# A change to a kernel

A Trainium2 kernel in Tile. Each change is traced through the code before it is run; then its result is given, and at the end why.

## The inputs

From the reference program:

~~~python
D_MODEL = 1024
BATCH = 1
SEQ = 1024
DEPTH = 2
DEC_BATCH = 1
DEC_SEQ = 512
PAST_LEN = 128
GRID_W = 64
BLOCK = 128
EPS = 1e-6
ROPE_THETA = 10000.0
A_HEADS = 8
A_KV_HEADS = 2
A_HEAD_DIM = 64
A_GROUP = A_HEADS // A_KV_HEADS
A_WIDTH = A_HEADS * A_HEAD_DIM
A_KV_WIDTH = A_KV_HEADS * A_HEAD_DIM
B_HEADS = 4
B_KEY_DIM = 64
B_VAL_DIM = 128
RET_CHUNK = 128
B_QK_WIDTH = B_HEADS * B_KEY_DIM
B_V_WIDTH = B_HEADS * B_VAL_DIM
C_HEADS = 16
C_KV_HEADS = 2
C_HEAD_DIM = 64
C_GROUP = C_HEADS // C_KV_HEADS
C_WIDTH = C_HEADS * C_HEAD_DIM
C_KV_WIDTH = C_KV_HEADS * C_HEAD_DIM
WINDOW = 128
REL_BUCKETS = 32
REL_MAX_DIST = 128
AB_SPLITS = [A_WIDTH, A_KV_WIDTH, A_KV_WIDTH, A_WIDTH, B_QK_WIDTH, B_QK_WIDTH, B_V_WIDTH, B_V_WIDTH]
AB_IN = sum(AB_SPLITS)
AB_OUT = A_WIDTH + B_V_WIDTH
C_IN = 2 * C_WIDTH + 2 * C_KV_WIDTH
C_OUT = C_WIDTH
N_EVEN = (DEPTH + 1) // 2
N_ODD = DEPTH // 2
kernel_name = 'hybrid_axial_retention_window_encoder'
F32 = jnp.float32
def setup_inputs(seed: int = 0) -> dict:
    key = jax.random.key(seed)
    ks = jax.random.split(key, 12)
    nrm = jax.random.normal
    base_decay = np.log(-np.log(1.0 - 2.0 ** (-5.0 - np.arange(B_HEADS)))).astype(np.float32)
    return {
        'x_prompt': nrm(ks[0], (BATCH, SEQ, D_MODEL), F32),
        'x_sample': nrm(ks[1], (DEC_BATCH, DEC_SEQ, D_MODEL), F32),
        'norm_g': 1.0 + 0.02 * nrm(ks[2], (DEPTH, D_MODEL), F32),
        'w_in_ab': nrm(ks[3], (N_EVEN, D_MODEL, AB_IN), F32) * (D_MODEL ** -0.5),
        'qk_norm_a': 1.0 + 0.02 * nrm(ks[4], (N_EVEN, 2, A_HEAD_DIM), F32),
        'ret_decay': jnp.asarray(base_decay) + 0.05 * nrm(ks[5], (N_EVEN, 2, B_HEADS), F32),
        'w_out_ab': nrm(ks[6], (N_EVEN, AB_OUT, D_MODEL), F32) * (AB_OUT ** -0.5),
        'w_in_c': nrm(ks[7], (N_ODD, D_MODEL, C_IN), F32) * (D_MODEL ** -0.5),
        'sink_c': 0.5 * nrm(ks[8], (N_ODD, C_HEADS), F32),
        'w_out_c': nrm(ks[9], (N_ODD, C_OUT, D_MODEL), F32) * (C_OUT ** -0.5),
        'rel_bias': 0.5 * nrm(ks[10], (REL_BUCKETS, C_HEADS), F32),
        'final_norm': 1.0 + 0.02 * nrm(ks[11], (D_MODEL,), F32),
    }
def setup_inputs(seed=0):
    import zlib
    import numpy as np
    out = dict(_drawn_inputs(seed))
    spreads = {}
    factors = {'norm_g': 3.317, 'qk_norm_a': 8.0, 'sink_c': 64.0, 'final_norm': 8.002}
    for name, (base, spread) in spreads.items():
        noise = np.random.default_rng([zlib.crc32(name.encode()), seed]).standard_normal(out[name].shape)
        drawn = base * np.exp(spread * noise) if base else spread * noise
        out[name] = __import__('jax').numpy.asarray(drawn.astype(out[name].dtype))
    for name, factor in factors.items():
        out[name] = (out[name] * factor).astype(out[name].dtype)
    return out
~~~

## The kernel

This version passes the check below. Parts that the changes do not touch are left out, as marked.

~~~python
import numpy as np
import concourse.bass as bass
import concourse.tile as tile
from concourse import mybir
from concourse.masks import make_identity
from concourse._compat import with_exitstack
F32 = mybir.dt.float32
F32R = mybir.dt.float32r
BF16 = mybir.dt.bfloat16
AF = mybir.ActivationFunctionType
ALU = mybir.AluOpType
AX = mybir.AxisListType
PSUM = bass.MemoryType.PSUM
DRAM = bass.MemoryType.DRAM
P = 128
D = 1024
KT = D // P
NB = 12
SEQS = ((0, 8), (8, 12))
NG = 3
GB = 4
CW = 256
EPS = 1e-6
NEG = -1e30
@with_exitstack
def trunk_kernel(ctx, tc, x, wab, woab, wc, woc, gT, qkg, ret, sink, relb, fng,
                 ropeA, ropeB, dist, kdist, qdist, onehot, wmask, out):
    nc = tc.nc
    dma = nc.sync.dma_start
    const = ctx.enter_context(tc.tile_pool(name="const", bufs=1))
    xp = ctx.enter_context(tc.tile_pool(name="xp", bufs=1))
    wp = ctx.enter_context(tc.tile_pool(name="wp", bufs=1))
    st = ctx.enter_context(tc.tile_pool(name="st", bufs=1))
# ... lines 34 to 40 stand in the diff
        return t if n is None else t[:, :n]
    def ps_s(name):
        return pp.tile([P, 1024], F32, tag="s", name=name, bufs=2)
    def ps_t(name):
        return pp.tile([P, 512], F32, tag="tr", name=name, bufs=2)
    def ps_p(name):
        return pp.tile([P, 512], F32, tag="pj", name=name, bufs=2)
    def small(name, n, bufs=2):
        return st.tile([P, n], F32, tag=name, name=name, bufs=bufs)
    def mm(ps, lhsT, rhs, start, stop):
# ... lines 51 to 60 stand in the diff
        nc.gpsimd.tensor_scalar(o, i, s, 1.0, ALU.mult, ALU.mult)
    def split(hi, lo, src, scale):
        if scale is None:
            nc.scalar.activation(hi, src, AF.Copy)
            nc.vector.tensor_tensor(lo, src, hi.bitcast(F32), ALU.subtract)
        else:
            nc.scalar.activation(hi, src, AF.Copy, scale=scale)
            nc.vector.scalar_tensor_tensor(lo, src, scale, hi.bitcast(F32), ALU.mult, ALU.subtract)
    X = {}
    def split_x(src, k, t, scale):
        for s in "hl":
            X[s, k, t] = xp.tile([P, 512], F32R, tag=f"x{s}{k}{t}", name=f"x{s}{k}{t}")
        split(X["h", k, t], X["l", k, t], src, scale)
    def load_w(arr, c, tag):
        ts = []
        for i in range(KT // 2):
            raw = wp.tile([P, 2 * CW], F32, tag="wraw", name="wraw", bufs=2)
            dma(out=raw, in_=arr[c, :, 2 * i:2 * i + 2, :].rearrange("p k n -> p (k n)"))
            w = wp.tile([P, 2, 2 * CW], F32R, tag=tag, name=tag, bufs=4)
            nc.gpsimd.tensor_scalar(w[:, 0, :], raw, 1.0, 1.0, ALU.mult, ALU.mult)
            nc.gpsimd.tensor_tensor(w[:, 1, :], raw, w[:, 0, :].bitcast(F32), ALU.subtract)
            ts.append(w)
        def get(s, k, a=0, n=CW):
            o = (k % 2) * CW + a
            return ts[k // 2][:, s, o:o + n]
        return get
    def proj_tm(ps, w, b):
        t, o = b // GB, (b % GB) * P
        for k in range(KT):
            xh, xl = X["h", k, t][:, o:o + P], X["l", k, t][:, o:o + P]
            mm(ps, xh, w(0, k), k == 0, False)
            mm(ps, xh, w(1, k), False, False)
            mm(ps, xl, w(0, k), False, k == KT - 1)
    def proj_pair(w, b, name):
        ps = ps_p(name)
# ... lines 96 to 109 stand in the diff
        return ss
    def block_rstd(halves):
# ... lines 112 to 118 stand in the diff
            for j in range(GB):
                transpose(ps[:, j * P:(j + 1) * P], blocks[j][k // 4][:, (k % 4) * P:(k % 4 + 1) * P])
            split_x(ps, k, t, g_sb[:, layer * KT + k:layer * KT + k + 1])
    def load_block(src, name):
        hs = []
        for i in range(2):
            h = buf("E", f"{name}{i}")
# ... lines 126 to 152 stand in the diff
            dma(out=o, in_=od[k][t])
            g = buf("H", "mg")
            dma(out=g, in_=gd[k][t])
            m = buf("H", "mm")
            nc.gpsimd.tensor_tensor(m, o, g, ALU.mult)
            split_x(m, k, t, 0.5)
        x1 = [load_block(res(t * GB + j), "xr") for j in range(GB)]
        for c in range(4):
            w = load_w(warr, c, "wg" if c % 2 else "w")
            for j in range(0, GB, 2):
                ps = proj_pair(w, t * GB + j, "pso")
                for i in range(2):
                    sl = x1[j + i][c // 2][:, (c % 2) * CW:(c % 2 + 1) * CW]
                    nc.vector.tensor_tensor(sl, ps[:, i * CW:(i + 1) * CW], sl, ALU.add)
        finish(t, x1)
    def scratch(name):
        return [[dr.tile([P, 512], F32, name=f"{name}{k}{t}")[:] for t in range(NG)] for k in range(KT)]
    o_ab, g_ab, o_c, g_c = scratch("oab"), scratch("gab"), scratch("oc"), scratch("gc")
    x1_d = [dr.tile([P, D], F32, name=f"x1d{b}")[:] for b in range(NB)]
    q_d = [[dr.tile([P, 512], F32, name=f"qd{g}_{b}")[:] for b in range(NB)] for g in range(2)]
    brow_d = dr.tile([16, 512], F32, name="browd")[:]
    btab_d = dr.tile([16, P, 512], F32, name="btabd")[:]
    sp_d = {(n, i): dr.tile([P, 1024 if i == 0 else 512], F32, name=f"sp{n}{i}")[:]
# ... lines 176 to 182 stand in the diff
    kdec = const.tile([P, 8], F32, name="kdec")
    cdec = const.tile([P, 8], F32, name="cdec")
    sink_s = const.tile([P, 16], F32, name="sink_s")
    def start_group(t):
        blocks = [load_block(x[t * GB + j], "xb") for j in range(GB)]
        if t == 0:
            dma(out=g_sb, in_=gT)
        for hs in blocks:
            r = block_rstd(hs)
            for h in hs:
                scale_pool(h, h, r)
        to_x(blocks, t, 0)
    w_next = load_w(wab, 0, "wg")
    start_group(0)
# ... lines 197 to 203 stand in the diff
    nc.scalar.activation(cdec, lg, AF.Exp, scale=float(P))
    dma(out=sink_s, in_=bcast(sink, 16))
    ropeb = buf("S4", "ropeb").rearrange("p (f b d) -> p f b d", f=2, b=8)
    dma(out=ropeb, in_=ropeB)
    dist_s = buf("T", "dist_s", 256).rearrange("p (a i) -> p a i", a=2)
    dma(out=dist_s, in_=dist)
    qd_s = buf("T", "qd_s", 256).rearrange("p (a i) -> p a i", a=2)
    dma(out=qd_s, in_=qdist)
    mrel = buf("S2", "mrel").rearrange("p (h i) -> p h i", h=4)
    qdec = buf("S4", "qdec").rearrange("p (h a i) -> p h a i", h=4, a=2)
    for h in range(4):
        nc.vector.tensor_scalar(mrel[:, h], dist_s[:, 0], lg[:, h:h + 1], None, ALU.mult)
        nc.vector.scalar_tensor_tensor(mrel[:, h], dist_s[:, 1], lg[:, 4 + h:5 + h], mrel[:, h], ALU.mult, ALU.add)
        nc.scalar.activation(mrel[:, h], mrel[:, h], AF.Exp)
        for i in range(2):
            nc.scalar.activation(qdec[:, h, i], qd_s[:, i], AF.Exp, scale=lg[:, 4 * i + h:4 * i + h + 1])
    start_group(1)
# ... lines 221 to 227 stand in the diff
    pb = ps_p("pb")
    mm(pb[:16], rb[:32], oh[:32], True, True)
    nc.vector.tensor_tensor(wm[:16], pb[:16], wm[:16], ALU.add)
    dma(out=brow_d, in_=wm[:16])
    dma(out=btab_d, in_=bass.AP(brow_d.tensor, brow_d.offset, [[512, 16], [0, P], [1, 512]]))
    def v4(t):
        return t.rearrange("p (b i) -> p b i", b=GB)
    def retention(h, w, b0, b1):
        n = b1 - b0
        stt = buf("S4" if n == 8 else "S2", "stt").rearrange("p (b e) -> p b e", e=P)
        nc.gpsimd.memset(stt[0:64, 0, :], 0.0)
        nc.gpsimd.memset(stt[64:128, n - 1, :], 0.0)
        kv = ps_s("kv").rearrange("p (b e) -> p b e", e=P)
        parts = list(range(0, n, GB))
        tiles = []
        for i0 in parts:
            zs = []
            ta, tb = v4(buf("T", "ta")), v4(buf("T", "tb"))
            for j in range(0, GB, 2):
                ps = proj_pair(w, b0 + i0 + j, "psb")
                z = buf("E", "z")
                nc.scalar.activation(z, ps, AF.Copy)
                z = z.rearrange("p (b d) -> p b d", b=2)
                zs.append(z)
                cosb, sinb = (ropeb[:, f, i0 + j:i0 + j + 2, :] for f in range(2))
                for i in range(2):
                    zi = z[:, :, i * 64:(i + 1) * 64]
                    nc.vector.tensor_tensor(ta[:, j:j + 2, i * 64:i * 64 + 64], zi, cosb, ALU.mult)
                    for f in range(2):
                        nc.gpsimd.tensor_tensor(
                            tb[:, j:j + 2, i * 64 + f * 32:i * 64 + f * 32 + 32], zi[:, :, (1 - f) * 32:(2 - f) * 32],
                            sinb[:, :, f * 32:f * 32 + 32], ALU.mult)
            vs = [zs[j // 2][:, j % 2, 128:256] for j in range(GB)]
            qk = v4(buf("Q", "qk"))
            nc.vector.tensor_tensor(qk, ta, tb, ALU.add)
            kfb = v4(buf("Q", "kfb"))
            for i in range(2):
                nc.vector.tensor_scalar(kfb[:, :, i * 64:i * 64 + 64], qk[:, :, 64:128],
                                        kdec[:, 4 * i + h:4 * i + h + 1], 0.125, ALU.mult, ALU.mult)
            pt = v4(ps_t("ptq"))
            for j in range(GB):
                transpose(pt[:, j, :], qk[:, j, :])
            qT, kT = v4(buf("H", "qT"))[:64], v4(buf("H", "kT"))[:64]
            nc.scalar.activation(qT, pt[0:64], AF.Copy)
            nc.scalar.activation(kT, pt[64:128], AF.Copy)
            qfb = v4(buf("Q", "qfb"))
            for i in range(2):
                nc.vector.tensor_tensor(qfb[64 * i:64 * i + 64], qT,
                                        qdec[:64, h, i, :].unsqueeze(1).to_broadcast([64, GB, P]), ALU.mult)
            pss = v4(ps_t("pss"))
            for j in range(GB):
                mm(kv[:, i0 + j, :], kfb[:, j, :], vs[j], True, True)
                mm(pss[:, j, :], kT[:, j, :], qT[:, j, :], True, True)
            sT = v4(buf("E", "sT"))
            nc.vector.scalar_tensor_tensor(sT, pss, 0.125, mrel[:, h].unsqueeze(1).to_broadcast([P, GB, P]),
                                           ALU.mult, ALU.mult)
            tiles.append((vs, qfb, sT))
        for i in range(n - 1):
            nc.vector.scalar_tensor_tensor(stt[0:64, i + 1, :], stt[0:64, i, :], cdec[0:64, h:h + 1],
                                           kv[0:64, i, :], ALU.mult, ALU.add)
            j = n - 1 - i
            nc.vector.scalar_tensor_tensor(stt[64:128, j - 1, :], stt[64:128, j, :], cdec[64:128, 4 + h:5 + h],
                                           kv[64:128, j, :], ALU.mult, ALU.add)
        for i0, (vs, qfb, sT) in zip(parts, tiles):
            po = ps_t("po")
            pov = v4(po)
            for j in range(GB):
                mm(pov[:, j, :], sT[:, j, :], vs[j], True, False)
# ... lines 296 to 304 stand in the diff
            for j in range(GB):
                transpose(v4(pt)[:, j, :], on[:, j, :])
            oT = buf("H", "oT")
            nc.scalar.activation(oT, pt, AF.Copy)
            dma(out=o_ab[4 + h][(b0 + i0) // GB], in_=oT)
    for h in range(4):
        w = w_next
        w_next = load_w(wab, h + 1, "wg" if h % 2 else "w")
        for (b0, b1) in SEQS:
            retention(h, w, b0, b1)
    ropes = buf("S4", "ropes").rearrange("p (f b d) -> p f b d", f=2, b=8)
    dma(out=ropes, in_=ropeA)
    qkg_s = buf("S2", "qkg_s", 256).rearrange("p (a f d) -> p a f d", a=2, f=2)
    dma(out=qkg_s.rearrange("p a f d -> p (a f d)"), in_=bcast(qkg, 256))
    nc.vector.tensor_scalar(qkg_s[:, 0], qkg_s[:, 0], 0.125, None, ALU.mult)
    rq, rk = (buf("S4", n).rearrange("p (f b d) -> p f b d", f=2, b=8) for n in ("rq", "rk"))
    for i, r_ in enumerate((rq, rk)):
        for f in range(2):
            nc.vector.tensor_tensor(r_[:, f], ropes[:, f],
                                    qkg_s[:, i, f, :].unsqueeze(1).to_broadcast([P, 8, 64]), ALU.mult)
# ... lines 325 to 333 stand in the diff
            nc.gpsimd.tensor_tensor(
                tb[:, :, :, f * 32:f * 32 + 32], z[:, :, :, (1 - f) * 32:(2 - f) * 32],
                sinb[:, :, f * 32:f * 32 + 32].unsqueeze(2).to_broadcast([P, 2, nh, 32]), ALU.mult)
        nc.vector.tensor_tensor(z, z, cosb.unsqueeze(2).to_broadcast([P, 2, nh, 64]), ALU.mult)
        for j in range(2):
            for o in outs(j):
                nc.vector.tensor_tensor(o, z[:, j], tb[:, j], ALU.add)
    def seq_tiles(dt, *names):
        return [[buf("S4", n + "0", None, dt), buf("S2", n + "1", None, dt)] for n in names]
    def at(pair, b):
        return pair[0][:, b * P:(b + 1) * P] if b < 8 else pair[1][:, (b - 8) * P:(b - 7) * P]
    def group(pair, t):
        return pair[0][:, t * 512:(t + 1) * 512] if t < 2 else pair[1]
    def spill(pair, name):
        for i in range(2):
            dma(out=sp_d[name, i], in_=pair[i].bitcast(F32))
    def unspill(pair, name, i):
        nc.gpsimd.dma_start(out=pair[i], in_=sp_d[name, i])
    wkv = w_next
    kv_raw = []
    wq0 = load_w(wab, 5, "w")
    for p in range(NB // 2):
        b = 2 * p
        ps = proj_pair(wkv, b, "pskv").rearrange("p (b c) -> p b c", b=2)
        kr = buf("E", "kr")
        z = buf("E", "zk", 256)
        zv = kr[:, 256:512].rearrange("p (b d) -> p b d", b=2)
        krv = kr[:, 0:256].rearrange("p (b h d) -> p b h d", b=2, h=2)
        nc.scalar.activation(z.rearrange("p (b d) -> p b d", b=2), ps[:, :, 0:128], AF.Copy)
        nc.scalar.activation(zv, ps[:, :, 128:256], AF.Copy)
        tb = buf("T", "tbk", 256)
        rope_norm(z, tb, 2, b % 8, rk, lambda j: [krv[:, j]])
        kv_raw.append((krv, kr[:, 256:512].rearrange("p (b h d) -> p b h d", b=2, h=2)))
    def q_chunk(g, w):
        for p in range(NB // 2):
            b = 2 * p
            ps = proj_pair(w, b, "psq")
            z = buf("E", "zq")
            nc.scalar.activation(z, ps, AF.Copy)
            tb = buf("T", "tbq")
            qd = [buf("Q", "qdw").rearrange("p (h c d) -> p h c d", h=4, c=2) for _ in range(2)]
            rope_norm(z, tb, 4, b % 8, rq, lambda j: [qd[j][:, :, c, :] for c in range(2)])
            for j in range(2):
                dma(out=q_d[g][b + j], in_=qd[j].rearrange("p h c d -> p (h c d)"))
    q_chunk(0, wq0)
    wq1 = load_w(wab, 6, "w")
    q_chunk(1, wq1)
    for i in (1, 0):
        K, V = seq_tiles(F32R, "K", "V")
        for t in range(NG):
            pt = ps_t("ptk")
            for j in range(GB):
                krv, zv = kv_raw[(t * GB + j) // 2]
                transpose(pt[0:64, j * P:(j + 1) * P], krv[:, j % 2, i, :])
                vb = at(V, t * GB + j)
                nc.scalar.activation(vb[:, 0:64], zv[:, j % 2, i, :], AF.Copy)
                nc.vector.tensor_tensor(vb[:, 64:128], zv[:, j % 2, i, :], vb[:, 0:64].bitcast(F32), ALU.subtract)
            kk = group(K, t)
            split(kk[0:64], kk[64:128], pt[0:64], None)
# ... lines 393 to 421 stand in the diff
        for h in range(4):
# ... lines 423 to 430 stand in the diff
            for c in range(nh):
# ... lines 432 to 437 stand in the diff
                nc.scalar.activation(eh[c], s[:, c * 512:(c + 1) * 512], AF.Exp, bias=nm[:, h:h + 1],
                                     accum_out=l[:, h, c:c + 1])
            if nh == 2:
                nc.vector.tensor_tensor(rl[:, h:h + 1], l[:, h, 0:1], l[:, h, 1:2], ALU.add)
                nc.vector.reciprocal(rl[:, h:h + 1], rl[:, h:h + 1])
            else:
                nc.vector.reciprocal(rl[:, h:h + 1], l[:, h, 0:1])
# ... lines 445 to 462 stand in the diff
            for i in range(2):
                dma(out=x1_d[t * GB + j][:, i * 512:(i + 1) * 512], in_=hs[i])
            r = block_rstd(hs)
            for h in hs:
                scale_pool(h, h, r)
        to_x(x1, t, 1)
    for t in range(NG):
        out_proj(t, woab, lambda b: x[b], o_ab, g_ab, fin_ab)
    wkv = load_w(wc, 0, "w")
    kd_raw = []
    for p in range(NB // 2):
        ps = proj_pair(wkv, 2 * p, "pskv").rearrange("p (b c) -> p b c", b=2)
        kd = buf("E", "kd").rearrange("p (b h c d) -> p b h c d", b=2, h=2, c=2)
        vr = buf("Q", "vr", 256).rearrange("p (b h d) -> p b h d", b=2, h=2)
        for j in range(2):
            nc.scalar.activation(kd[:, j], ps[:, j, 0:128].rearrange("p (h d) -> p h d", h=2).unsqueeze(2)
# ... lines 479 to 485 stand in the diff
            pt = ps_t("ptk")
            for j in range(GB):
                b = t * GB + j
                kd, vr = kd_raw[b // 2]
                transpose(pt[:, j * P:(j + 1) * P], kd[:, b % 2, i].rearrange("p c d -> p (c d)"))
                vb = at(V, b)
                nc.scalar.activation(vb[:, 0:64], vr[:, b % 2, i, :], AF.Copy)
                nc.vector.tensor_tensor(vb[:, 64:128], vr[:, b % 2, i, :], vb[:, 0:64].bitcast(F32), ALU.subtract)
            split(group(KH, t), group(KL, t), pt, None)
        if i == 1:
# ... lines 496 to 515 stand in the diff
        for h in range(4):
# ... lines 517 to 560 stand in the diff
        for j, hs in enumerate(x2):
            r = block_rstd(hs)
            for i, h in enumerate(hs):
                nc.vector.scalar_tensor_tensor(h, h, r, fn[:, i * 512:(i + 1) * 512], ALU.mult, ALU.mult)
                dma(out=out[t * GB + j][:, i * 512:(i + 1) * 512], in_=h)
    for t in range(NG):
        out_proj(t, woc, lambda b: x1_d[b], o_c, g_c, fin_c)
def _constants():
    perm = np.concatenate([np.arange(0, 64, 2), np.arange(1, 64, 2)])
    f16 = (10000.0 ** (-np.arange(16) / 16)).astype(np.float32)
    f32 = (10000.0 ** (-np.arange(32) / 32)).astype(np.float32)
    pos = np.arange(1024)
    angA = np.concatenate([(pos // 64).astype(np.float32)[:, None] * f16,
                           (pos % 64).astype(np.float32)[:, None] * f16], axis=1)
    angB = pos.astype(np.float32)[:, None] * f32
    def table(a):
        a = a.astype(np.float64)
        c, s = np.cos(a), np.sin(a)
        t = np.stack([np.concatenate([c, c], 1), np.concatenate([-s, s], 1)]).astype(np.float32)
        return np.ascontiguousarray(t.reshape(2, 8, P, 64).transpose(2, 0, 1, 3))
    i = np.arange(P)
    dist = np.stack([np.maximum(i[None, :] - i[:, None], 0), np.maximum(i[:, None] - i[None, :], 0)], 1)
    kdist = np.stack([127 - i] * 4 + [i] * 4, 1)
    qdist = np.broadcast_to(np.stack([i + 1, P - i]), (P, 2, P))
    rel = np.arange(512) - 255
# ... lines 586 to 592 left out
    return perm, dict(ropeA=table(angA), ropeB=table(angB), dist=f(dist), kdist=f(kdist), qdist=f(qdist),
                      onehot=f(onehot), wmask=f(wmask))
def _chunks(w, cols):
    w = w[:, cols] if cols is not None else w
    n = w.shape[1] // CW
    return np.ascontiguousarray(w.reshape(KT, P, n, CW).transpose(2, 1, 0, 3))
def kernel(x_prompt, x_sample, norm_g, w_in_ab, qk_norm_a, ret_decay, w_out_ab, w_in_c, sink_c, w_out_c,
           rel_bias, final_norm):
    import concourse.bacc as bacc
    from concourse.bass_utils import run_bass_kernel_spmd
    A = np.asarray
    perm, consts = _constants()
    r = np.arange
    qa, ka, va, ga, qb, kb, vb, gb = 0, 512, 640, 768, 1280, 1536, 1792, 2304
    cols = []
    for h in range(4):
        cols += [qb + 64 * h + perm, kb + 64 * h + perm, vb + 128 * h + r(128)]
# ... lines 610 to 617 left out
    inputs = dict(
        x=np.concatenate([A(x_prompt)[0], A(x_sample)[0]], axis=0).reshape(NB, P, D),
        wab=_chunks(A(w_in_ab)[0], cols),
        woab=_chunks(A(w_out_ab)[0], None),
        wc=_chunks(A(w_in_c)[0], colc),
        woc=_chunks(A(w_out_c)[0], None),
        gT=np.ascontiguousarray(A(norm_g).reshape(2, KT, P).transpose(2, 0, 1).reshape(P, 2 * KT)),
# ... lines 625 to 628 left out
        fng=np.ascontiguousarray(A(final_norm).reshape(1, D)),
# ... lines 630 to 633 left out
    for name in ["x", "wab", "woab", "wc", "woc", "gT", "qkg", "ret", "sink", "relb", "fng",
# ... lines 635 to 638 left out
    args.append(nc.dram_tensor("out_y", (NB, P, D), F32, kind="ExternalOutput").ap())
    with tile.TileContext(nc, schedule_with_timeline_sim=True) as tc:
        trunk_kernel(tc, *args)
    res = run_bass_kernel_spmd(nc, [arrays], core_ids=[0])
    y = res.results[0]["out_y"].reshape(NB * P, D)
    return y[None, :1024].copy(), y[None, 1024:].copy()
~~~

## The check

Each version is built for the chip and then run in the instruction-level simulator with its race detector on. The run must end, and the outputs must be finite and agree with the reference within bounds. A version can fail by a data race, a semaphore race, a deadlock, NaN or inf, wrong values, a read of memory that it has not written, or a refusal by the build. The simulator fills memory that was never written with NaN and refuses most reads of bytes that still belong to an earlier tile. Tile gives a tile its slot at its first write; tiles of one tag take their slots in the order in which the code first writes them, while other ready work may be reordered; a deadlock over slots is found when the kernel is built. The race detector takes semaphore waits and drains, with what follows from them, as order. Queue order serves between TensorE's matmuls and transposes, except in the row-tile case below; on another engine it does not order a compute instruction's write after an earlier compute instruction's read, whatever the distance. It also counts as data races, when nothing orders them, two engines on one PSUM bank and 32-partition quadrant, reads included; two matmuls from different row tiles of one tiling mode into one bank and quadrant; and two Pool instructions in which different Q7 cores both read or both write the same 16 partitions, the cores being counted from each operand's start partition. A wait on an engine's compute instruction covers its earlier compute instructions. Most reads of SBUF or PSUM bytes last written under another tensor's name are refused, padding included.

## Change 1, to the kernel above

~~~diff
--- before.py
+++ after.py
@@ -34,7 +34,7 @@
     wk = ctx.enter_context(tc.tile_pool(name="wk", bufs=1))
     pp = ctx.enter_context(tc.tile_pool(name="pp", bufs=1, space=PSUM))
     dr = ctx.enter_context(tc.tile_pool(name="dr", bufs=1, space=DRAM))
-    BUFS = dict(E=12, S4=3, S2=3, H=4, Q=6, T=3, O=2)
+    BUFS = dict(E=12, S4=3, S2=3, H=4, Q=8, T=2, O=2)
     SIZE = dict(E=512, S4=1024, S2=512, H=512, Q=512, T=512, O=512)
     def buf(tag, name, n=None, dt=F32):
         t = wk.tile([P, SIZE[tag]], dt, tag=tag, name=name, bufs=BUFS[tag])
@@ -51,10 +51,10 @@
         nc.tensor.matmul(ps, lhsT=lhsT, rhs=rhs, start=start, stop=stop)
     def bcast(ap, n):
         return bass.AP(ap.tensor, ap.offset, [[0, P], [1, n]])
-    def rstd_of(ss, n, width, tag, bufs=2):
-        ms = small(tag + "m", width, bufs)
+    def rstd_of(ss, n, width):
+        ms = small("ms", 8, 3)[:, :width]
         nc.vector.tensor_scalar(ms, ss, 1.0 / n, EPS, ALU.mult, ALU.add)
-        r = small(tag + "r", width, bufs)
+        r = small("rstd", 8, 4)[:, :width]
         nc.gpsimd.tensor_tensor(r, ms, nhalf[:, :width], ALU.pow)
         return r
     def scale_pool(o, i, s):
@@ -96,14 +96,13 @@
         for j in range(2):
             proj_tm(ps[:, j * CW:(j + 1) * CW], w, b + j)
         return ps
-    def proj_fm(ps, w, a, t):
-        for k in range(KT):
-            mm(ps, w(0, k, a, P), X["h", k, t], k == 0, False)
-            mm(ps, w(0, k, a, P), X["l", k, t], False, False)
-            mm(ps, w(1, k, a, P), X["h", k, t], False, k == KT - 1)
+    def proj_fm_k(ps, w, a, t, k):
+        mm(ps, w(0, k, a, P), X["h", k, t], k == 0, False)
+        mm(ps, w(0, k, a, P), X["l", k, t], False, False)
+        mm(ps, w(1, k, a, P), X["h", k, t], False, k == KT - 1)
     def transpose(o, i):
         nc.tensor.transpose(o, i, ident)
-    def sumsq(src, tag, bufs=12):
+    def sumsq(src, tag, bufs=4):
         ss = small(tag, 1, bufs)
         junk = buf("O", "junk", src.shape[-1])
         nc.scalar.activation(junk, src, AF.Square, accum_out=ss)
@@ -112,7 +111,7 @@
         s0, s1 = (sumsq(h, f"ss{i}") for i, h in enumerate(halves))
         ss = small("ssum", 1, 4)
         nc.vector.tensor_tensor(ss, s0, s1, ALU.add)
-        return rstd_of(ss, D, 1, "nx", 4)
+        return rstd_of(ss, D, 1)
     def to_x(blocks, t, layer):
         for k in range(KT):
             ps = ps_t("trx")
@@ -126,27 +125,34 @@
             dma(out=h, in_=src[:, i * 512:(i + 1) * 512])
             hs.append(h)
         return hs
-    def gate_unit(w, j, k, t, gd):
+    def gate_pieces(w, j, k, t, gd):
         ps = ps_p("psg")
-        proj_fm(ps, w, j * P, t)
+        for kk in range(KT):
+            proj_fm_k(ps, w, j * P, t, kk)
+            if kk < KT - 1:
+                yield
         th = buf("T", "th")
         nc.scalar.activation(th, ps, AF.Tanh, scale=0.5)
-        g = buf("T", "gg")
-        nc.vector.scalar_tensor_tensor(g, th, 1.0, ps, ALU.add, ALU.mult)
-        dma(out=gd[k][t], in_=g)
-    class Gates:
-        def __init__(self, warr, c0, gd):
-            self.todo = [(c, j, t) for c in range(4) for t in range(NG) for j in range(2)]
-            self.warr, self.c0, self.gd, self.w = warr, c0, gd, {}
-        def step(self):
-            if self.todo:
-                c, j, t = self.todo.pop(0)
-                if c not in self.w:
-                    self.w[c] = load_w(self.warr, self.c0 + c, "wg")
-                gate_unit(self.w[c], j, 2 * c + j, t, self.gd)
+        nc.vector.scalar_tensor_tensor(th, th, 1.0, ps, ALU.add, ALU.mult)
+        dma(out=gd[k][t], in_=th)
+        yield
+    def gate_stream(warr, c0, gd):
+        for c in range(4):
+            w = load_w(warr, c0 + c, "wg")
+            for t in range(NG):
+                for j in range(2):
+                    yield from gate_pieces(w, j, 2 * c + j, t, gd)
+    class Fill:
+        def __init__(self, gen, total, steps):
+            self.gen, self.rate, self.acc = gen, total / steps, 0.0
+        def step(self, n=1.0):
+            self.acc += self.rate * n
+            while self.acc >= 1.0:
+                self.acc -= 1.0
+                next(self.gen, None)
         def rest(self):
-            while self.todo:
-                self.step()
+            for _ in self.gen:
+                pass
     def out_proj(t, warr, res, od, gd, finish):
         for k in range(KT):
             o = buf("T", "mo")
@@ -176,7 +182,7 @@
             for n in ("ak", "av", "ch", "cl", "cv") for i in range(2)}
     ident = const.tile([P, P], F32, name="ident")
     make_identity(nc, ident)
-    nhalf = const.tile([P, 16], F32, name="nhalf")
+    nhalf = const.tile([P, 8], F32, name="nhalf")
     nc.vector.memset(nhalf, -0.5)
     g_sb = const.tile([P, 2 * KT], F32, name="g_sb")
     lg = const.tile([P, 8], F32, name="lg")
@@ -197,7 +203,7 @@
     dma(out=lg, in_=bcast(ret, 8))
     nc.scalar.activation(lg, lg, AF.Exp)
     nc.vector.tensor_scalar(lg, lg, -1.0, None, ALU.mult)
-    kd_s = small("kd_s", 8, 1)
+    kd_s = small("ms", 8, 3)
     dma(out=kd_s, in_=kdist)
     nc.vector.tensor_tensor(kdec, kd_s, lg, ALU.mult)
     nc.scalar.activation(kdec, kdec, AF.Exp)
@@ -221,7 +227,7 @@
     start_group(2)
     oh = buf("H", "oh")
     dma(out=oh[:32], in_=onehot)
-    rb = small("rb", 16, 1)
+    rb = buf("H", "rb", 16)
     dma(out=rb[:32], in_=relb)
     wm = buf("H", "wm")
     dma(out=wm[:16], in_=wmask)
@@ -296,9 +302,9 @@
                 mm(pov[:, j, :], qfb[:, j, :], stt[:, i0 + j, :], False, True)
             sq = buf("O", "sq")
             nc.scalar.activation(sq, po, AF.Square)
-            ss = small("ssb", GB)
+            ss = small("ssa", 8)[:, :GB]
             nc.vector.tensor_reduce(ss, v4(sq), AX.X, ALU.add)
-            r = rstd_of(ss, P, GB, "rb")
+            r = rstd_of(ss, P, GB)
             on = v4(buf("O", "on"))
             nc.vector.tensor_tensor(on, pov, r.unsqueeze(2).to_broadcast([P, GB, P]), ALU.mult)
             pt = ps_t("pto")
@@ -325,9 +331,9 @@
     def rope_norm(z, tb, nh, pos, tab, outs):
         z, tb = (a.rearrange("p (b h d) -> p b h d", b=2, h=nh) for a in (z, tb))
         nc.scalar.activation(tb, z, AF.Square)
-        ss = small(f"ssa{nh}", 2 * nh)
+        ss = small("ssa", 8)[:, :2 * nh]
         nc.vector.tensor_reduce(ss.rearrange("p (b h) -> p b h", b=2), tb, AX.X, ALU.add)
-        r = rstd_of(ss, 64, 2 * nh, f"ra{nh}").rearrange("p (b h) -> p b h", b=2)
+        r = rstd_of(ss, 64, 2 * nh).rearrange("p (b h) -> p b h", b=2)
         nc.vector.tensor_tensor(z, z, r.unsqueeze(3).to_broadcast([P, 2, nh, 64]), ALU.mult)
         cosb, sinb = tab[:, 0, pos:pos + 2, :], tab[:, 1, pos:pos + 2, :]
         for f in range(2):
@@ -393,29 +399,68 @@
         if i == 1:
             spill(K, "ak")
             spill(V, "av")
-    def pv_heads(eget, nkb, vget, od, k0, t, j):
-        po = ps_p("po")
-        for kb in range(nkb):
+    class Back:
+        def __init__(self, eget, n, vget, od, k0, t, j):
+            self.n, self.eget, self.vget, self.od, self.k0, self.t, self.j = n, eget, vget, od, k0, t, j
+            self.e = {}
+            self.po = None
+        def T(self, kb):
             pt = ps_t("pte")
             for h in range(4):
-                transpose(pt[:, h * P:(h + 1) * P], eget(h, kb))
-            eh, el = buf("H", "eh", None, F32R), buf("H", "el", None, F32R)
+                transpose(pt[:, h * P:(h + 1) * P], self.eget(h, kb))
+            self.e[kb] = eh, el = buf("H", "eh", None, F32R), buf("H", "el", None, F32R)
             split(eh, el, pt, None)
-            mm(po, vget(kb), eh, kb == 0, False)
-            mm(po, vget(kb), el, False, kb == nkb - 1)
-        lo = buf("O", "olo")[:64].rearrange("p (h q) -> p h q", h=4)
-        nc.scalar.activation(lo, po[64:128].rearrange("p (h q) -> p h q", h=4), AF.Copy)
-        oT = buf("O", "oT", 256).rearrange("p (a q) -> p a q", a=2)
-        pov = po[0:64].rearrange("p (a c q) -> p a c q", a=2, c=2)
-        lov = lo.rearrange("p (a c) q -> p a c q", c=2)
-        for c in range(2):
-            nc.vector.tensor_tensor(oT[64 * c:64 * c + 64], pov[:, :, c, :], lov[:, :, c, :], ALU.add)
-        for a in range(2):
-            dma(out=od[k0 + a][t][:, j * P:(j + 1) * P], in_=oT[:, a, :])
-    def attn_a(g, b):
-        t, j = b // GB, b % GB
-        s0, s1 = (0, 8) if b < 8 else (8, 12)
-        nh = (s1 - s0) // GB
+        def PV(self, kb):
+            if kb == 0:
+                self.po = ps_p("po")
+            po = self.po
+            eh, el = self.e[kb]
+            mm(po, self.vget(kb), eh, kb == 0, False)
+            mm(po, self.vget(kb), el, False, kb == self.n - 1)
+            if kb < self.n - 1:
+                return
+            lo = buf("O", "olo")[:64].rearrange("p (h q) -> p h q", h=4)
+            nc.scalar.activation(lo, po[64:128].rearrange("p (h q) -> p h q", h=4), AF.Copy)
+            oT = buf("O", "oT", 256).rearrange("p (a q) -> p a q", a=2)
+            pov = po[0:64].rearrange("p (a c q) -> p a c q", a=2, c=2)
+            lov = lo.rearrange("p (a c) q -> p a c q", c=2)
+            for c in range(2):
+                nc.vector.tensor_tensor(oT[64 * c:64 * c + 64], pov[:, :, c, :], lov[:, :, c, :], ALU.add)
+            for a in range(2):
+                dma(out=self.od[self.k0 + a][self.t][:, self.j * P:(self.j + 1) * P], in_=oT[:, a, :])
+    def pipeline(units, prep, front, plan, fill):
+        ctx_p, pend, back = {}, [], None
+        ctx_p[0] = prep(units[0])
+        for i in range(len(units) + 1):
+            gen = front(units[i], ctx_p.pop(i)) if i < len(units) else iter(())
+            res = {}
+            def advance(n):
+                for _ in range(n):
+                    try:
+                        next(gen)
+                    except StopIteration as e:
+                        if e.value is not None:
+                            res["back"] = e.value
+                        return
+            if back is None:
+                advance(1000)
+                ctx_p[1] = prep(units[1])
+            else:
+                for kb in range(back.n):
+                    back.T(kb)
+                    advance(plan(back.n, kb))
+                    if kb == back.n // 2 and i + 1 < len(units):
+                        ctx_p[i + 1] = prep(units[i + 1])
+                    fill.step()
+                    for f in pend:
+                        f()
+                    pend = [lambda bk=back, kb=kb: bk.PV(kb)]
+                advance(1000)
+            back = res.get("back")
+        for f in pend:
+            f()
+    def prep_a(u):
+        g, b = u
         qd = buf("Q", "qd")
         dma(out=qd, in_=q_d[g][b])
         pt = ps_t("ptq")
@@ -423,8 +468,22 @@
             transpose(pt[:, h * P:(h + 1) * P], qd[:, h * P:(h + 1) * P])
         qh, ql = buf("Q", "qh", None, F32R), buf("Q", "ql", None, F32R)
         split(qh, ql, pt, None)
-        nm, rl = small("nma", 4), small("rla", 4)
-        l = small("la", 8).rearrange("p (h c) -> p h c", h=4)
+        return qh, ql
+    kv_a = {0: (K, V)}
+    def front_a(u, ctx):
+        g, b = u
+        qh, ql = ctx
+        t, j = b // GB, b % GB
+        s0, s1 = (0, 8) if b < 8 else (8, 12)
+        nh = (s1 - s0) // GB
+        if g not in kv_a:
+            kv_a[g] = seq_tiles(F32R, "K", "V")
+            for i in range(2):
+                unspill(kv_a[g][0], "ak", i)
+                unspill(kv_a[g][1], "av", i)
+        K, V = kv_a[g]
+        nm, rl = small("nm", 4), small("rl", 4)
+        l = small("l", 8).rearrange("p (h c) -> p h c", h=4)
         es = []
         for h in range(4):
             s = ps_s("s")
@@ -432,6 +491,8 @@
                 kk = group(K, s0 // GB + c)
                 mm(s[:, c * 512:(c + 1) * 512], qh[:, h * P:(h + 1) * P], kk, True, False)
                 mm(s[:, c * 512:(c + 1) * 512], ql[:, h * P:(h + 1) * P], kk, False, True)
+                if c < nh - 1:
+                    yield
             nc.vector.tensor_reduce(nm[:, h:h + 1], s[:, :nh * 512], AX.X, ALU.max, negate=True)
             eh = [buf("E", "e") for c in range(nh)]
             for c in range(nh):
@@ -445,18 +506,12 @@
             for c in range(nh):
                 scale_pool(eh[c], eh[c], rl[:, h:h + 1])
             es.append(eh)
-        pv_heads(lambda h, kb: es[h][kb // 4][:, (kb % 4) * P:(kb % 4 + 1) * P], s1 - s0,
-                 lambda kb: at(V, s0 + kb), o_ab, 2 * g, t, j)
-    gates = Gates(wab, 7, g_ab)
-    for g in range(2):
-        if g == 1:
-            K, V = seq_tiles(F32R, "K", "V")
-            for i in range(2):
-                unspill(K, "ak", i)
-                unspill(V, "av", i)
-        for b in range(NB):
-            attn_a(g, b)
-            gates.step()
+            yield
+        return Back(lambda h, kb: es[h][kb // 4][:, (kb % 4) * P:(kb % 4 + 1) * P], s1 - s0,
+                    lambda kb: at(V, s0 + kb), o_ab, 2 * g, t, j)
+    PLAN = {8: [2, 1, 1, 2, 1, 1, 0, 0], 4: [3, 2, 2, 1], 3: [3, 1, 0], 2: [3, 1]}
+    gates = Fill(gate_stream(wab, 7, g_ab), 192, 2 * (8 * 8 + 4 * 4))
+    pipeline([(g, b) for g in range(2) for b in range(NB)], prep_a, front_a, lambda n, kb: PLAN[n][kb], gates)
     gates.rest()
     def fin_ab(t, x1):
         for j, hs in enumerate(x1):
@@ -479,7 +534,6 @@
                                  .to_broadcast([P, 2, 2, 64]), AF.Copy)
         nc.scalar.activation(vr.rearrange("p b h d -> p b (h d)"), ps[:, :, 128:256], AF.Copy)
         kd_raw.append((kd, vr))
-    wq = load_w(wc, 1, "w")
     for i in (1, 0):
         KH, KL, V = seq_tiles(F32R, "KH", "KL", "V")
         for t in range(NG):
@@ -496,20 +550,77 @@
             spill(KH, "ch")
             spill(KL, "cl")
             spill(V, "cv")
-    def q_unit(w, j, t, qst):
+    def q_pieces(w, j, t, qst):
         ps = ps_p("psq")
-        proj_fm(ps, w, j * P, t)
+        for k in range(KT):
+            proj_fm_k(ps, w, j * P, t, k)
+            if k < KT - 1:
+                yield
         for e in range(2):
             r0, r1 = 64 * e, 64 - 64 * e
             q = qst[2 * j + e]
             split(q[r0:r0 + 64], q[r1:r1 + 64], ps[r0:r0 + 64], 0.125)
-    def attn_c(c, b, qst, bias):
+        yield
+    kv_c = {0: (KH, KL, V)}
+    qs = {}
+    bias_c = {}
+    class FillC:
+        def __init__(self):
+            self.gates, self.cur, self.acc, self.left = gate_stream(wc, 5, g_c), iter(()), 0.0, 0
+        def fill_set(self, n):
+            if n < 4 * NG:
+                c, t = n // NG, n % NG
+                if t == 0:
+                    self.w = load_w(wc, 1 + c, "w")
+                qs[n] = [buf("Q", f"qs{h}", None, F32R) for h in range(4)]
+            for j in range(2):
+                if n < 4 * NG:
+                    yield from q_pieces(self.w, j, t, qs[n])
+                if n > 0:
+                    for _ in range(KT):
+                        next(self.gates, None)
+                        yield
+        def start(self, n):
+            for _ in self.cur:
+                pass
+            self.cur = self.fill_set(n)
+            self.rate = 32 / 11.0
+        def step(self):
+            self.acc += self.rate
+            while self.acc >= 1.0:
+                self.acc -= 1.0
+                next(self.cur, None)
+        def rest(self):
+            for _ in self.cur:
+                pass
+            for _ in self.gates:
+                pass
+    fillc = FillC()
+    fillc.start(0)
+    def prep_c(u):
+        c, b = u
+        if c not in bias_c:
+            bias_c[c] = [buf("E", "bias", 384) for h in range(4)]
+            for h in range(4):
+                dma(out=bias_c[c][h], in_=bass.AP(btab_d.tensor, btab_d.offset + (4 * c + h) * P * 512 + 127,
+                                                  [[511, P], [1, 384]]))
+        if c // 2 not in kv_c:
+            kv_c[c // 2] = seq_tiles(F32R, "KH", "KL", "V")
+            for i in range(2):
+                for x_, n in zip(kv_c[c // 2], ("ch", "cl", "cv")):
+                    unspill(x_, n, i)
+    def front_c(u, ctx):
+        c, b = u
         t, j = b // GB, b % GB
+        if j == 0:
+            fillc.start(c * NG + t + 1)
+        KH, KL, V = kv_c[c // 2]
+        bias = bias_c[c]
         s0, s1 = (0, 8) if b < 8 else (8, 12)
         k0, k1 = max(b - 1, s0), min(b + 2, s1)
         nk = (k1 - k0) * P
         bo = (k0 - b + 1) * P
-        mx, nm, l, se, rl = (small(n, 4) for n in ("mxc", "nmc", "lc", "sec", "rlc"))
+        mx, nm, l, se, rl = (small(n, 8 if n == "l" else 4) for n in ("mx", "nm", "l", "se", "rl"))
         es = [buf("E", "ec", 384) for h in range(4)]
         i = 0 if b < 8 else 1
         rr = slice((k0 - 8 * i) * P, (k1 - 8 * i) * P)
@@ -517,44 +628,27 @@
             if h % 2 == 0:
                 s2 = ps_s("sc")
             s = s2[:, (h % 2) * 512:(h % 2) * 512 + nk]
-            q = qst[h][:, j * P:(j + 1) * P]
+            q = qs[c * NG + t][h][:, j * P:(j + 1) * P]
             mm(s, q, KH[i][:, rr], True, False)
             mm(s, q, KL[i][:, rr], False, True)
             nc.vector.tensor_tensor_reduce(es[h][:, :nk], s, bias[h][:, bo:bo + nk], 1.0,
                                            sink_s[:, 4 * c + h:4 * c + h + 1], ALU.add, ALU.max, mx[:, h:h + 1])
-        nc.vector.tensor_scalar(nm, mx, -1.0, None, ALU.mult)
-        for h in range(4):
-            nc.scalar.activation(es[h][:, :nk], es[h][:, :nk], AF.Exp, bias=nm[:, h:h + 1], accum_out=l[:, h:h + 1])
-        nc.vector.tensor_tensor(se, sink_s[:, 4 * c:4 * c + 4], nm, ALU.add)
-        nc.scalar.activation(se, se, AF.Exp)
-        nc.vector.tensor_tensor(l, l, se, ALU.add)
-        nc.vector.reciprocal(rl, l)
-        for h in range(4):
-            scale_pool(es[h][:, :nk], es[h][:, :nk], rl[:, h:h + 1])
-        pv_heads(lambda h, kb: es[h][:, kb * P:(kb + 1) * P], k1 - k0, lambda kb: at(V, k0 + kb), o_c, 2 * c, t, j)
-    gates = Gates(wc, 5, g_c)
-    for c in range(4):
-        if c > 0:
-            wq = load_w(wc, 1 + c, "w")
-        if c == 2:
-            KH, KL, V = seq_tiles(F32R, "KH", "KL", "V")
-            for i in range(2):
-                unspill(KH, "ch", i)
-                unspill(KL, "cl", i)
-                unspill(V, "cv", i)
-        bias = [buf("E", "bias", 384) for h in range(4)]
-        for h in range(4):
-            dma(out=bias[h], in_=bass.AP(btab_d.tensor, btab_d.offset + (4 * c + h) * P * 512 + 127,
-                                         [[511, P], [1, 384]]))
-        for t in range(NG):
-            qst = [buf("Q", f"qs{h}", None, F32R) for h in range(4)]
-            for j in range(2):
-                q_unit(wq, j, t, qst)
-            for j in range(GB):
-                attn_c(c, t * GB + j, qst, bias)
-                if j % 2:
-                    gates.step()
-    gates.rest()
+            if h % 2:
+                p = slice(h - 1, h + 1)
+                nc.vector.tensor_scalar(nm[:, p], mx[:, p], -1.0, None, ALU.mult)
+                for a in (h - 1, h):
+                    nc.scalar.activation(es[a][:, :nk], es[a][:, :nk], AF.Exp, bias=nm[:, a:a + 1],
+                                         accum_out=l[:, a:a + 1])
+                nc.vector.tensor_tensor(se[:, p], sink_s[:, 4 * c + h - 1:4 * c + h + 1], nm[:, p], ALU.add)
+                nc.scalar.activation(se[:, p], se[:, p], AF.Exp)
+                nc.vector.tensor_tensor(l[:, p], l[:, p], se[:, p], ALU.add)
+                nc.vector.reciprocal(rl[:, p], l[:, p])
+                for a in (h - 1, h):
+                    scale_pool(es[a][:, :nk], es[a][:, :nk], rl[:, a:a + 1])
+            yield
+        return Back(lambda h, kb: es[h][:, kb * P:(kb + 1) * P], k1 - k0, lambda kb: at(V, k0 + kb), o_c, 2 * c, t, j)
+    pipeline([(c, b) for c in range(4) for b in range(NB)], prep_c, front_c, lambda n, kb: PLAN[n][kb], fillc)
+    fillc.rest()
     fn = buf("S4", "fn")
     dma(out=fn, in_=bcast(fng, D))
     def fin_c(t, x2):
~~~

### Trace

**Step 1, inventory.**
- `BUFS`: Q 6 to 8, T 3 to 2.
- `rstd_of`: shared tags "ms" (3) and "rstd" (4), width 8. `sumsq` bufs 12 to 4.
- `proj_fm_k`, `gate_pieces`, `gate_stream`, `Fill`: gate matmuls in eight pieces on one "pj" bank; `th` updated in place.
- `nhalf` is 8 wide; `kd_s` moves to "ms", `rb` to H; "ssa" is shared.
- `Back`, `pipeline`, `prep_a`, `front_a`: front of unit i is interleaved with transposes and late PV of unit i-1 (tags E, H, Q, s, tr, pj, S4, S2).
- `FillC`, `prep_c`, `front_c`: the same for layer C; `qs` sets in Q, `bias` in E, K/V reload in prep.

**Step 2, SBUF bytes per partition.** The pool `wk` holds E 24, S4 12, S2 6, H 8, Q 16, T 4 and O 4 KiB, which makes 74. `xp` is 48 x 2 = 96 KiB. `wp` is 4 + 16 + 16 = 36 KiB. That is 206 KiB = 210944 bytes. Const is 512 + 32 + 64 + 96 + 64 = 768. In `st`, at 32 bytes per slot: ms 3, rstd 4, ss0 4, ss1 4, ssum 4, then ssa, nm, rl, l, mx, se at 2 each = 31 slots = 992. The total is 212704. The Trainium skill's SBUF page gives 224 - 16 = about 208 KiB = 212992. It fits, with little left. PSUM is 4 + 2 + 2 banks, as before.

**Step 3, small tags.** Does width 8 cover every use? `2 * nh` is at most 8, GB is 4, and `nhalf[:, :width]` stays inside 8. `l` is 8 wide in both layers, and C touches only 0:4, each column written by `accum_out` before the add. No column is read unwritten. `kd_s` fills all 8 columns by DMA. H holds `oh`, `rb`, `wm`, three of four slots.

**Step 4, T with two slots.** `dist_s` and `qd_s` fill both and are last read by the `mrel`/`qdec` loop. Retention then needs `ta` and `tb`, both freed by the `qk` add. `gate_pieces` needs one, `rope_norm` one, `mo` one. No holder waits on a third.

**Step 5, E in layer A.** Twelve slots, while two units of 8 would need 16. Back has n=8 and front has nh=2, so each head costs two yields, and `PLAN[8]` is 2,1,1,2,1,1,0,0.
- T(0), two advances: head 0 writes 2, total 10.
- T(1), one: head 1 stops after its first matmuls.
- T(2), one: head 1 finishes, total 12.
- T(3) is the last reader of `es[h][0]` for all h, which frees 4. Two advances: head 2, total 10.
- T(4), T(5): head 3, total 12.
Crossing from n=8 to nh=1 (unit 7 to 8), 8 + 4 = 12. From n=4 to nh=2 (unit 11 to 12), 4 + 8 = 12. Every claim is preceded in code by its release.

**Step 6, H and pj.** T(kb) fills two H slots. `pend` then runs PV(kb-1), freeing the other two before T(kb+1). The final PV of unit i-1 runs after T(0) of unit i, four slots again. The lambda binds `bk=back, kb=kb`, so it keeps the old unit. On "pj", PV(0) claims a bank only after the previous PV(n-1) has been emitted; at most one `psg` is open. That is two banks. Do the open groups clear each other? `start` clears only its own bank, per the Trainium skill's PSUM page, and `po` and `psg` have separate banks.

**Step 7, generator bookkeeping.** `gate_pieces` yields seven times plus once, eight pieces; 24 units give 192, and `rest` drains any remainder. Iteration 0 preps units 0 and 1; later ones prep i+1 at `kb == back.n // 2`, once each. An exhausted front raises StopIteration with value None, so `res["back"]` is not overwritten. In the last iteration `iter(())` gives no back and the trailing loop issues the final PV.

**Step 8, Q.** In layer A, `qh, ql` of unit i plus `qd, qh, ql` of i+1 make 5 of 8. In layer C, `vr` holds six until the K/V loop ends. Set 0 is produced by the drain in `fillc.start(1)`, before `qs[0]` is read. `fillc.start(n+2)` at the first unit of set n+1 drains set n+1, then set n+2 reuses the slots of set n, whose last q matmul came with the previous front. Live sets: 2 x 4 = 8. Set 12 has only gates; twelve sets of two gate units match 24.

**Step 9, weights.** `fill_set(3c)` loads "w" after all q pieces of set 3c-1. `psq` ends with its eighth piece before `psg` starts. The gate loads under "wg" follow the final use of the previous chunk. Nothing keeps an old weight needed later.

**Step 10, layer C bias in E.** Iteration 11 has back unit 10 (n=3, `PLAN` 3,1,0). At kb=1 the front has advanced 4, so all four heads of unit 11 have read `bias_c[0]`. Then `prep_c` claims four slots: es(10) 4 + es(11) 4 + new bias 4 = 12. The old bias has no later reader. This closes.

**Step 11, K/V turnover.** In layer A, unit 12's front claims K1 and V1 while unit 11's PV still needs V0[1]. S2 has three slots: one free, one from K0[1], whose last read came in front 11. V0[1] is not needed by anyone.
In layer C all three S2 slots are full. `prep_c` of unit 24 runs in iteration 23 at kb=1. KH0[1] and KL0[1] are finished, but V1[1] must wait for V0[1], still read by PVs of units 22 and 23, which are emitted later. Is this a cycle? The blocked instruction is the Pool DMA `unspill(x_, n, i)` for "cv", i=1. The waiting PVs need T of unit 23, its splits, H, tr and pj slots, none tied to S2. Unit 23's `scale_pool` calls were already emitted. Front 24 reads index 0 of KH, KL, in S4 slots whose readers ended with earlier blocks. V1[1] is first needed by PV of unit 32. With ready work allowed past a slot wait, the DMA is placed behind the release, so no cycle forms.

**Step 12, operands and values.** `proj_fm_k` keeps the three products, with start only on the first and stop only on the last. Splitting C's softmax into head pairs leaves each head's own max, sink term and sum. The new slices are ordinary Vector/Scalar operands in SBUF. PSUM is still read only by Scalar and Vector; Pool receives SBUF operands only. `kv_a[0]` and `kv_c[0]` hold the i=0 tiles, and spills hold i=1, which matches g=1 and c//2=1.

**Step 13, weighing.** No fault was found. The riskiest access is the reload of V1[1] into the slot of V0[1]; it closes because the PVs of units 22 and 23 rest on nothing behind it, and `kv_c[c // 2]` index 1 of V is not read before unit 32. The remaining doubts are that same slot wait in the builder and the few spare bytes. The forecast is a pass.

Verdict before the run: it passes the check (chance of passing: 82 in 100).

### Result

The version passed the check.

## Why change 1 passed

A near version read memory that it had not written, or went out of bounds:

~~~text
RuntimeError: Attempt to read data for sbuf tensor qs2_12860 (id: 2021) accessed memory that's potentially conflicting with
  - qs0_12392 (line 40, id: 1939)
~~~

From that version to this one (the hunks that bear on the fault; 12 others are left out):

~~~diff
--- before.py
+++ after.py
@@ -566,19 +565,37 @@
     qs = {}
     bias_c = {}
-    def fill_c():
-        gen = gate_stream(wc, 5, g_c)
-        for c in range(4):
-            w = load_w(wc, 1 + c, "w")
-            for t in range(NG):
-                qs[c, t] = [buf("Q", f"qs{h}", None, F32R) for h in range(4)]
-                for j in range(2):
-                    yield from q_pieces(w, j, t, qs[c, t])
-                if (c, t) != (0, 0):
-                    for _ in range(16):
-                        next(gen, None)
+    class FillC:
+        def __init__(self):
+            self.gates, self.cur, self.acc, self.left = gate_stream(wc, 5, g_c), iter(()), 0.0, 0
+        def fill_set(self, n):
+            if n < 4 * NG:
+                c, t = n // NG, n % NG
+                if t == 0:
+                    self.w = load_w(wc, 1 + c, "w")
+                qs[n] = [buf("Q", f"qs{h}", None, F32R) for h in range(4)]
+            for j in range(2):
+                if n < 4 * NG:
+                    yield from q_pieces(self.w, j, t, qs[n])
+                if n > 0:
+                    for _ in range(KT):
+                        next(self.gates, None)
                         yield
-        for _ in gen:
-            yield
-    fillc = Fill(fill_c(), 16 * 24 - 16, 4 * 34)
+        def start(self, n):
+            for _ in self.cur:
+                pass
+            self.cur = self.fill_set(n)
+            self.rate = 32 / 11.0
+        def step(self):
+            self.acc += self.rate
+            while self.acc >= 1.0:
+                self.acc -= 1.0
+                next(self.cur, None)
+        def rest(self):
+            for _ in self.cur:
+                pass
+            for _ in self.gates:
+                pass
+    fillc = FillC()
+    fillc.start(0)
     def prep_c(u):
         c, b = u
@@ -596,6 +613,6 @@
         c, b = u
         t, j = b // GB, b % GB
-        while (c, t) not in qs:
-            next(fillc.gen)
+        if j == 0:
+            fillc.start(c * NG + t + 1)
         KH, KL, V = kv_c[c // 2]
         bias = bias_c[c]
@@ -612,5 +629,5 @@
                 s2 = ps_s("sc")
             s = s2[:, (h % 2) * 512:(h % 2) * 512 + nk]
-            q = qs[c, t][h][:, j * P:(j + 1) * P]
+            q = qs[c * NG + t][h][:, j * P:(j + 1) * P]
             mm(s, q, KH[i][:, rr], True, False)
             mm(s, q, KL[i][:, rr], False, True)
@@ -631,6 +648,4 @@
             yield
         return Back(lambda h, kb: es[h][:, kb * P:(kb + 1) * P], k1 - k0, lambda kb: at(V, k0 + kb), o_c, 2 * c, t, j)
-    for _ in range(16):
-        next(fillc.gen)
     pipeline([(c, b) for c in range(4) for b in range(NB)], prep_c, front_c, lambda n, kb: PLAN[n][kb], fillc)
     fillc.rest()
~~~

The change could most easily have broken where a head of the next q set is read while that set is still being written in pieces. `qs[n]` is filled in with four `buf("Q", ...)` names before `q_pieces` writes any of them. What keeps it right is `if j == 0: fillc.start(c * NG + t + 1)`, because `start` first runs `for _ in self.cur: pass`. Every `split` of the current set therefore stands in the program before the first `mm(s, q, ...)`.

The near version had `while (c, t) not in qs: next(fillc.gen)`. That test is met as soon as the names exist. By recount (not run), its rate is 368/136. Before the front of unit 16, 40 steps give 108 pieces, while set 4 needs 112. Its pair j = 0 (`qs0`, `qs1`) is then written and j = 1 is not. `PLAN[3]` advances three heads after the first transpose, so head 2 reads `qs2`. The message names exactly that tensor, over bytes of `qs0`; that this is unit 16 is likely. The deciding rule is in the message and the stated check: most reads of bytes last written under another tensor's name are refused, this matmul's read of `qs2` among them.

On a chip. No chip run of this version is shown, and a pass in the simulator leaves that open.

The trace in hindsight. The forecast was right. Step 8 decided it: "drains set n+1" before its first reader, with eight live Q slots, is what the code does. One sentence of step 11 is false as written: "V0[1] is not needed by anyone" contradicts the sentences before it, since unit 11's PV still reads V0[1]; what holds is that neither K1[1] nor V1[1] needs its slot. The recounts hold: 212704 bytes with little to spare, E at 10 and 12, 24 gate units.

Step 11 rests on "With ready work allowed past a slot wait", which leans on the stated rule that other ready work may be reordered; the pass settles that slot wait and the spare bytes. Step 13 ranked the V1[1] reload as riskiest, whereas the near version broke on the q sets, which step 8 had closed.

To carry over. When a producer is cut into generator pieces that run beside its consumer, check that the consumer's guard forces the last write to be emitted, and not merely that the tile's name exists; count the pieces at each set's first reader, since an average rate may cover the early sets and miss a later one.
